# A change to a kernel

A Trainium2 kernel in Tile for eight cores. Each change is traced through the code before it is run; then its result is given, and at the end why.

## The inputs

From the reference program:

~~~python
D_MODEL = 1024
BATCH = 1
SEQ = 512
DEPTH = 4
N_MIXERS = 3
N_MLA_LAYERS = (DEPTH + 2) // 3
N_SWA_LAYERS = (DEPTH + 1) // 3
N_FOX_LAYERS = DEPTH // 3
BLOCK = 128
NEG_INF = -1e30
RMS_EPS = 1e-6
LN_EPS = 1e-5
DEEPNORM_ALPHA = (2 * DEPTH) ** 0.25
DEEPNORM_BETA = (8 * DEPTH) ** -0.25
MLA_HEADS = 16
MLA_NOPE_DIM = 64
MLA_ROPE_DIM = 32
MLA_V_DIM = 64
MLA_Q_RANK = 384
MLA_KV_RANK = 256
ROPE_THETA = 10000.0
MLA_WIDTH = MLA_HEADS * MLA_V_DIM
MLA_IN = MLA_Q_RANK + MLA_KV_RANK + MLA_ROPE_DIM + MLA_WIDTH
SWA_Q_HEADS = 16
SWA_KV_HEADS = 4
SWA_GROUP = SWA_Q_HEADS // SWA_KV_HEADS
SWA_HEAD_DIM = 64
WINDOW = 128
SWA_WIDTH = SWA_Q_HEADS * SWA_HEAD_DIM
SWA_KV_WIDTH = SWA_KV_HEADS * SWA_HEAD_DIM
SWA_IN = 2 * SWA_WIDTH + 2 * SWA_KV_WIDTH
FOX_HEADS = 16
FOX_HEAD_DIM = 64
FOX_WIDTH = FOX_HEADS * FOX_HEAD_DIM
FOX_IN = 4 * FOX_WIDTH + FOX_HEADS
kernel_name = "hybrid_mla_swa_fox_deepnorm"
_drawn_inputs = setup_float32
def setup_float32(seed: int = 0) -> dict:
    key = jax.random.key(0)
    ks = jax.random.split(key, 16)
    def nrm(k, shape, scale):
        return jax.random.normal(k, shape, jnp.float32) * scale
    return {
        "x": nrm(ks[0], (BATCH, SEQ, D_MODEL), 1.0),
        "ln_g": 1.0 + nrm(ks[1], (DEPTH, D_MODEL), 0.02),
        "ln_b": nrm(ks[2], (DEPTH, D_MODEL), 0.02),
        "mla_w_in": nrm(ks[3], (N_MLA_LAYERS, D_MODEL, MLA_IN), D_MODEL ** -0.5),
        "mla_q_norm": 1.0 + nrm(ks[4], (N_MLA_LAYERS, MLA_Q_RANK), 0.02),
        "mla_w_q_up": nrm(ks[5], (N_MLA_LAYERS, MLA_Q_RANK, MLA_HEADS * (MLA_NOPE_DIM + MLA_ROPE_DIM)), MLA_Q_RANK ** -0.5),
        "mla_kv_norm": 1.0 + nrm(ks[6], (N_MLA_LAYERS, MLA_KV_RANK), 0.02),
        "mla_w_kv_up": nrm(ks[7], (N_MLA_LAYERS, MLA_KV_RANK, MLA_HEADS * (MLA_NOPE_DIM + MLA_V_DIM)), MLA_KV_RANK ** -0.5),
        "mla_w_out": nrm(ks[8], (N_MLA_LAYERS, MLA_WIDTH, D_MODEL), DEEPNORM_BETA * MLA_WIDTH ** -0.5),
        "swa_w_in": nrm(ks[9], (N_SWA_LAYERS, D_MODEL, SWA_IN), D_MODEL ** -0.5),
        "swa_sinks": nrm(ks[10], (N_SWA_LAYERS, SWA_Q_HEADS), 0.5),
        "swa_w_out": nrm(ks[11], (N_SWA_LAYERS, SWA_WIDTH, D_MODEL), DEEPNORM_BETA * SWA_WIDTH ** -0.5),
        "fox_w_in": nrm(ks[12], (N_FOX_LAYERS, D_MODEL, FOX_IN), D_MODEL ** -0.5),
        "fox_b_f": jax.random.uniform(ks[13], (N_FOX_LAYERS, FOX_HEADS), jnp.float32, 1.0, 4.0),
        "fox_w_out": nrm(ks[14], (N_FOX_LAYERS, FOX_WIDTH, D_MODEL), DEEPNORM_BETA * FOX_WIDTH ** -0.5),
    }
def setup_float32(seed=0):
    import zlib
    import numpy as np
    out = dict(_drawn_inputs(seed))
    spreads = {}
    factors = {'mla_q_norm': 8.0, 'mla_kv_norm': 8.0, 'swa_sinks': 8.0, 'fox_b_f': 2.877}
    for name, (base, spread) in spreads.items():
        noise = np.random.default_rng([zlib.crc32(name.encode()), seed]).standard_normal(out[name].shape)
        drawn = base * np.exp(spread * noise) if base else spread * noise
        out[name] = jnp.asarray(drawn.astype(out[name].dtype))
    for name, factor in factors.items():
        out[name] = (out[name] * factor).astype(out[name].dtype)
    return out
def setup_inputs():
    return {k: jnp.asarray(v).astype(jnp.bfloat16) for k, v in setup_float32(0).items()}
~~~

## The kernel

This version passes the check below. Parts that the changes do not touch are left out, as marked.

~~~python
import numpy as np
import concourse.bass as bass
from concourse import mybir
BF = mybir.dt.bfloat16
H = mybir.dt.float16
F32 = mybir.dt.float32
ACT = mybir.ActivationFunctionType
OP = mybir.AluOpType
AX = mybir.AxisListType
GROUP = [list(range(8))]
ALPHA = 8 ** 0.25
SHARD = ("core_a", "core_b", "hbm")
NEG = -1e30
def input_shard_spec():
    return {
        "ln_g": (None, SHARD),
        "ln_b": (None, SHARD),
        "mla_w_q_up": (None, None, SHARD),
        "mla_w_kv_up": (None, None, SHARD),
        "mla_w_out": (None, None, SHARD),
        "swa_w_out": (None, None, SHARD),
        "fox_w_out": (None, None, SHARD),
        "swa_sinks": (None, SHARD),
        "fox_b_f": (None, SHARD),
    }
def _bf(a):
    import ml_dtypes
    return np.asarray(a, np.float32).astype(ml_dtypes.bfloat16)
def _consts():
# ... lines 30 to 32 left out
    cb = np.zeros((128, 9, 128), np.float32)
# ... lines 34 to 42 left out
    ch = np.zeros((128, 5, 128), np.float32)
# ... lines 44 to 56 left out
    trig = np.stack(
        [
            np.concatenate([one, cos32, sin32]),
            np.concatenate([cos32, sin32, one]),
            np.tile(cos32, (4, 1)),
            np.tile(sin32, (4, 1)),
# ... lines 63 to 71 left out
    for h in range(16):
        slope = 8.0 * 2.0 ** (-8.0 * (h + 1) / 16)
        def split(v):
            v = np.asarray(v, np.float64)
            out = []
            for _ in range(3):
                t = np.asarray(_bf(v), np.float64)
                out.append(t)
                v = v - t
            return out
        for t, s in enumerate(split(np.full(512, slope))):
            qaug[h, t] = s
# ... lines 84 to 87 left out
    for c in range(8):
# ... lines 89 to 91 left out
        kq[c, :64, 3] = kaug
    return _bf(cb), ch.astype(np.float16), trig.astype(np.float16), _bf(kq)
def kernel(tc, ins, outs):
    nc = tc.nc
    out = outs[0]
    cb_np, ch_np, trig_np, kq_np = _consts()
    cb_d = nc.inline_tensor(cb_np, name="k_cb")
    ch_d = nc.inline_tensor(ch_np, name="k_ch")
    trig_d = nc.inline_tensor(trig_np, name="k_trig")
    kq_d = nc.inline_tensor(kq_np, name="k_kq")
    from contextlib import ExitStack
    with ExitStack() as es:
        cp = es.enter_context(tc.sbuf_pool(name="const", bufs=1))
        wk = es.enter_context(tc.sbuf_pool(name="work", bufs=2))
        pp = es.enter_context(tc.psum_pool(name="psum", bufs=6))
        zp = es.enter_context(tc.psum_pool(name="psumz", bufs=2))
        es.enter_context(nc.allow_low_precision(reason="16-bit matmul operands"))
        es.enter_context(nc.allow_non_contiguous_dma(reason="small parameter vectors"))
        pid_sp = nc.sync.partition_id()
        def bank(dt=F32):
            return pp.tile([128, 512 if dt == F32 else 1024], dt, name="bank")
        ld = nc.sync.dma_start
        nc.scalar.preload_act_table_set("natural_log_exp_and_others")
        x = ins["x"]
        xin = cp.tile([128, 4, 1024], BF, name="xin")
        for hf in range(2):
            ld(out=xin[:, 2 * hf:2 * hf + 2, :],
               in_=x[0, 256 * hf:256 * hf + 256, :].rearrange("(b p) d -> p b d", p=128))
            if hf == 0:
                cb = cp.tile([128, 9, 128], BF, name="cb")
                ld(out=cb[:], in_=cb_d[:, :, :])
        ch = cp.tile([128, 5, 128], H, name="ch")
        ld(out=ch[:], in_=ch_d[:, :, :])
        identb, identh = cb[:, 0, :], ch[:, 0, :]
        onesb = cb[:, 6, :]
        G = cp.tile([128, 2, 8], F32, name="G")
        nc.vector.memset(G[:], 1.0)
        Gb = cp.tile([128, 2, 5], BF, name="Gb")
        lng_b = cp.tile([128, 2, 4], BF, name="lng_b")
        MLA = []
        SW = {}
        FX = {}
        def wslice(name, j, start, n, tag, out_ap=None):
            t = out_ap
            if t is None:
                t = cp.tile([128, 8, n], BF, name=tag)[:]
            ld(out=t, in_=ins[name][j, :, bass.ds(start, n)].rearrange("(k p) n -> p k n", p=128))
            return t
        lr_off = pid_sp * 128
        def load_mla(j):
            w = {}
            w["lr"] = wslice("mla_w_in", j, lr_off, 128, f"wlr{j}")
            w["g"] = wslice("mla_w_in", j, pid_sp * 128 + 672, 128, f"wg{j}")
            qraw = cp.tile([128, 3, 2, 96], BF, name=f"wqr{j}")
            ld(out=qraw[:].rearrange("p r h d -> p r (h d)"),
               in_=ins["mla_w_q_up"][j].rearrange("(r p) n -> p r n", p=128))
            q = cp.tile([128, 2, 3, 128], BF, name=f"wq{j}")
            g = nc.gpsimd
            g.tensor_copy(q[:, 0, :, 0:96], qraw[:, :, 0, :])
            g.tensor_copy(q[:, 0, :, 96:112], qraw[:, :, 0, 80:96])
            g.tensor_copy(q[:, 0, :, 112:128], qraw[:, :, 0, 64:80])
            g.tensor_copy(q[:, 1, :, 64:128], qraw[:, :, 1, 0:64])
            g.tensor_copy(q[:, 1, :, 0:32], qraw[:, :, 1, 64:96])
            g.tensor_copy(q[:, 1, :, 32:48], qraw[:, :, 1, 80:96])
            g.tensor_copy(q[:, 1, :, 48:64], qraw[:, :, 1, 64:80])
            w["q"] = q
            kvraw = cp.tile([128, 2, 256], BF, name=f"wkvr{j}")
            ld(out=kvraw[:], in_=ins["mla_w_kv_up"][j].rearrange("(r p) n -> p r n", p=128))
            kv = cp.tile([128, 2, 2, 2, 64], BF, name=f"wkv{j}")
            for r in range(2):
                g.tensor_copy(kv[:, r], kvraw[:, r, :].rearrange("p (h t d) -> p t h d", h=2, t=2))
            w["kv"] = kv
            w["o"] = cp.tile([128, 8, 128], BF, name=f"wo{j}")
            ld(out=w["o"][:], in_=ins["mla_w_out"][j].rearrange("(k p) n -> p k n", p=128))
            return w
        m0 = load_mla(0)
        for j in range(2):
            ld(out=Gb[:, j, 0:3], in_=ins["mla_q_norm"][j].rearrange("(r p) -> p r", p=128))
            ld(out=Gb[:, j, 3:5], in_=ins["mla_kv_norm"][j].rearrange("(r p) -> p r", p=128))
        ld(out=lng_b[:, 0, :], in_=ins["ln_g"].rearrange("l p -> p l"))
        ld(out=lng_b[:, 1, :], in_=ins["ln_b"].rearrange("l p -> p l"))
        nc.vector.tensor_copy(G[:, :, 0:5], Gb[:])
        pid_v = nc.vector.partition_id()
        gvec = cp.tile([128, 2], F32, name="gvec")
        nc.vector.tensor_copy(gvec[:].unsqueeze(2), G[:, :, bass.ds(pid_v, 1)])
        lnp = cp.tile([128, 2, 4], F32, name="lnp")
        nc.vector.tensor_copy(lnp[:], lng_b[:])
        xo = cp.tile([128, 4, 128], BF, name="xo")
        ld(out=xo[:], in_=x[0, :, bass.ds(pid_sp * 128, 128)].rearrange("(b p) d -> p b d", p=128))
        trig = cp.tile([128, 4, 512], H, name="trig")
        ld(out=trig[:], in_=trig_d[:, :, :])
        sw_q = wslice("swa_w_in", 0, pid_sp * 128, 128, "swq")
        sw_k = cp.tile([128, 8, 2, 64], BF, name="swk")
        kvo = (pid_sp // 2) * 64
        for i in range(2):
            wslice("swa_w_in", 0, kvo + 1024, 64, "", sw_k[:, :, i, :])
        sw_vg = cp.tile([128, 8, 192], BF, name="swvg")
        wslice("swa_w_in", 0, kvo + 1280, 64, "", sw_vg[:, :, 0:64])
        wslice("swa_w_in", 0, pid_sp * 128 + 1536, 128, "", sw_vg[:, :, 64:192])
        sw_o = cp.tile([128, 8, 128], BF, name="swo")
        ld(out=sw_o[:], in_=ins["swa_w_out"][0].rearrange("(k p) n -> p k n", p=128))
        kq_t = cp.tile([128, 4, 512], BF, name="kq_t")
        ld(out=kq_t[:], in_=kq_d[bass.ds(pid_sp, 1), :, :, :].rearrange("a p t s -> (a p) t s"))
        sink_b = cp.tile([128, 2], BF, name="sink_b")
        ld(out=sink_b[:], in_=ins["swa_sinks"][0:1, :].to_broadcast([128, 2]))
        bf_b = cp.tile([128, 2], BF, name="bf_b")
        for i in range(2):
            ld(out=bf_b[:, i:i + 1], in_=ins["fox_b_f"][0:1, 1 - i:2 - i].to_broadcast([128, 1]))
        fx_q = wslice("fox_w_in", 0, pid_sp * 128, 128, "fxq")
        fx_k = wslice("fox_w_in", 0, pid_sp * 128 + 1024, 128, "fxk")
        fx_vg = cp.tile([128, 8, 258], BF, name="fxvg")
        wslice("fox_w_in", 0, pid_sp * 128 + 2048, 128, "", fx_vg[:, :, 0:128])
        wslice("fox_w_in", 0, pid_sp * 128 + 3088, 128, "", fx_vg[:, :, 128:256])
        for i in range(2):
            wslice("fox_w_in", 0, pid_sp * 2 + (3073 - i), 1, "", fx_vg[:, :, 256 + i:257 + i])
        fx_o = cp.tile([128, 8, 128], BF, name="fxo")
        ld(out=fx_o[:], in_=ins["fox_w_out"][0].rearrange("(k p) n -> p k n", p=128))
        m1 = load_mla(1)
        gb_bc = cp.tile([128, 2, 128], BF, name="gb_bc")
        ld(out=gb_bc[:, 0, :], in_=ins["ln_g"][3:4, :].to_broadcast([128, 128]))
        ld(out=gb_bc[:, 1, :], in_=ins["ln_b"][3:4, :].to_broadcast([128, 128]))
        eps = cp.tile([128, 2], F32, name="eps")
        nc.gpsimd.memset(eps[:, 0:1], 1e-6)
        nc.gpsimd.memset(eps[:, 1:2], 1e-5)
        sink = cp.tile([128, 2], F32, name="sink")
        nc.vector.tensor_scalar(sink[:], sink_b[:], 8.0, None, OP.mult)
        fx_qk = cp.tile([128, 4, 512], BF, name="fx_qk")
        nc.gpsimd.memset(fx_qk[:], 0.0)
        nc.gpsimd.memset(fx_qk[64:65, 0, :], 1.0)
        nc.gpsimd.memset(fx_qk[96:97, 0, :], 1.0)
        nc.gpsimd.memset(fx_qk[0:1, 1, :], 1.0)
        nc.gpsimd.memset(fx_qk[32:33, 1, :], 1.0)
        losel = cp.tile([128, 1], F32, name="losel")
        nc.gpsimd.memset(losel[:], 0.0)
        nc.gpsimd.memset(losel[32:33, :], -1.0)
        nc.gpsimd.memset(losel[96:97, :], -1.0)
        LF = cp.tile([128, 4, 2, 128], BF, name="LF")
        nc.gpsimd.memset(LF[:], 0.0)
        ml_qk = [cp.tile([128, 4, 512], H, name=f"ml_qk{j}") for j in range(2)]
        V = [cp.tile([128, 4, 2, 65], H, name=f"V{l}") for l in range(4)]
        for l in range(4):
            nc.gpsimd.memset(V[l][:, :, :, 64:65], 1.0)
        rows = [[cp.tile([128, 512], BF, name=f"rows{j}{hf}") for hf in range(2)] for j in range(2)]
        for j in range(2):
            for hf in range(2):
                nc.gpsimd.memset(rows[j][hf][:], 0.0)
        def gather(pairs, stream):
            with tc.collective(replica_groups=GROUP, shared_outs=[d for d, _, _ in pairs], sems=1,
                               stream=stream) as cc:
                (recv,) = cc.sems
                inc = 0
                for dst, src, pat in pairs:
                    inc += cc.remote_dma_broadcast_einops(dst, src, remote_sem=recv, repeat=pat)
                cc.wait_inc(recv, inc, acquire=[d for d, _, _ in pairs])
        SLOT = "R p f -> S p R f"
        def transpose_x(hf):
            xt = cp.tile([128, 8, 256], BF, name=f"xT0{hf}")
            for b in range(2):
                ps = bank(BF)
                for k in range(8):
                    nc.tensor.transpose(ps[:, k * 128:(k + 1) * 128],
                                        xin[:, 2 * hf + b, k * 128:(k + 1) * 128], identb)
                src = ps[:].rearrange("p (k s) -> p k s", k=8)
                nc.vector.tensor_copy(xt[:, 0:4, b * 128:(b + 1) * 128], src[:, 0:4, :])
                nc.scalar.copy(xt[:, 4:8, b * 128:(b + 1) * 128], src[:, 4:8, :])
            return xt
        def silu(l, hf, src):
            n = src.shape[1]
            gc = wk.tile([128, n, 128], F32, name=f"gc{n}")
            nc.vector.tensor_scalar(gc[:], src, -44.0, None, OP.max)
            e = wk.tile([128, n, 128], F32, name=f"ge{n}")
            nc.scalar.activation(e[:], gc[:], ACT.Exp, scale=-1.0)
            nc.scalar.activation(e[:], e[:], ACT.Ln, bias=1.0)
            sg = wk.tile([128, n, 128], F32, name=f"gs{n}")
            nc.scalar.activation(sg[:], e[:], ACT.Exp, scale=-1.0)
            s = wk.tile([128, n, 128], H, name=f"sg{n}", bufs=4)
            nc.gpsimd.tensor_tensor(s[:], gc[:], sg[:], OP.mult)
            return s
        def attention(l, hf, QK, scale, sg_of, window, klo=None):
            b0 = 2 * hf
            m = wk.tile([128, 2, 2], F32, name="m")
            D = wk.tile([128, 2, 2, 128], BF, name="D")
            def scores(bi, hs, tiles, both):
                b = b0 + bi
                k0 = max(0, b - 1) if window else 0
                W = (b + 1 - k0) * 128
                for h in hs:
# ... lines 279 to 282 left out
                    if window and W == 256:
                        nc.tensor.matmul(ps[:, o:o + 128], identb, cb[:, 3, :], start=False, stop=False)
                    nc.tensor.matmul(ps[:, o + W - 128:o + W], identb, cb[:, 1, :], start=False, stop=True)
                if both:
                    nc.vector.reduce_max(m[:, bi, :], tiles[0][:, 0:2 * W].rearrange("p (h w) -> p h w", h=2),
# ... lines 288 to 292 left out
            if window:
                dm = wk.tile([128, 2, 2], F32, name="dm")
# ... lines 295 to 308 left out
            PT = {}
            def raw(h, grp, ps):
                for gi, (j, q0, n, o) in enumerate(grp):
                    qs = (b0 + q0) * 128
# ... lines 313 to 324 left out
            def shift(h, gi, grp, ps):
                tot = grp[-1][3] + grp[-1][2] * 128
                for j, q0, n, o in grp:
                    nc.tensor.matmul(ps[:, o:o + n * 128], onesb,
                                     D[:, h, q0:q0 + n, :].rearrange("p b s -> p (b s)"),
                                     start=False, stop=True, skip_group_check=True)
                pt = wk.tile([128, 512], H, name=f"pt{h}{gi}")
                nc.scalar.activation(pt[:, 0:tot], ps[:, 0:tot], ACT.Exp, scale=scale)
                for j, q0, n, o in grp:
                    for i in range(n):
                        PT[h, j, q0 + i] = pt[:, o + i * 128:o + (i + 1) * 128]
            mb = wk.tile([128, 2, 2], BF, name="mb")
            def diag(bi, hs):
                if window:
                    nc.vector.tensor_tensor(m[:, bi, :], m[:, bi, :], sink[:], OP.max)
                for h in hs:
                    nc.vector.tensor_scalar(D[:, h, bi, :], identb, m[:, bi, h:h + 1], -1.0, OP.mult, OP.mult)
# ... lines 342 to 354 left out
            else:
                for h in range(2):
# ... lines 357 to 360 left out
                    for gi, grp in enumerate(groups):
                        held.append(bank())
                        raw(h, grp, held[gi])
                    if h == 1:
# ... lines 365 to 367 left out
            r = wk.tile([128, 2, 2], F32, name="r")
            if window:
                nc.vector.tensor_copy(mb[:], m[:])
                nc.vector.tensor_tensor(dm[:], sink[:].unsqueeze(1).to_broadcast([128, 2, 2]), mb[:], OP.subtract)
                nc.scalar.activation(dm[:], dm[:], ACT.Exp, scale=scale)
            yield
            O = bank()
            Ov = O[:, 0:260].rearrange("p (b h d) -> p b h d", b=2, h=2)
            for bi in range(2):
                for h in range(2):
                    js = [j for (hh, j, q) in PT if hh == h and q == bi]
                    for n, j in enumerate(js):
                        nc.tensor.matmul(Ov[:, bi, h, :], PT[h, j, bi], V[l][:, j, h, :],
                                         start=(n == 0), stop=(n == len(js) - 1))
            if window:
                nc.vector.tensor_tensor(r[:], Ov[:, :, :, 64], dm[:], OP.add)
                nc.vector.reciprocal(r[:], r[:])
            else:
                nc.vector.reciprocal(r[:], Ov[:, :, :, 64])
            og = wk.tile([128, 2, 128], H, name="og")
            for bi in range(2):
                sg = sg_of(bi)
                for h in range(2):
                    nc.vector.scalar_tensor_tensor(og[:, bi, h * 64:(h + 1) * 64], Ov[:, bi, h, 0:64],
                                                   r[:, bi, h:h + 1], sg[:, h * 64:(h + 1) * 64],
                                                   OP.mult, OP.mult)
            ps = bank(H)
            for bi in range(2):
                nc.tensor.transpose(ps[:, bi * 128:(bi + 1) * 128], og[:, bi, :], identh)
            oT = wk.tile([128, 256], H, name="oT")
            nc.scalar.copy(oT[:], ps[:, 0:256])
            return oT
        own = {}
        def project_out(l, hf, oT, wo):
            stream = "AB"[hf]
            oall = wk.tile([128, 8, 256], H, name=f"oall{hf}")
            gather([(oall[:], oT[:], SLOT)], stream)
            yield
            z = zp.tile([128, 512], F32, name="z")
            for b in range(2):
                zb = z[:, b * 128:(b + 1) * 128]
                if l == 0:
                    for i in (1, 2):
                        nc.tensor.matmul(zb, ch[:, i, :], xo[:, 2 * hf + b, :], start=(i == 1), stop=False)
                else:
                    for i in (1, 2):
                        nc.tensor.matmul(zb, own[hf][:, b * 128:(b + 1) * 128], ch[:, i, :],
                                         start=(i == 1), stop=False)
                for k in range(8):
                    nc.tensor.matmul(zb, oall[:, k, b * 128:(b + 1) * 128], wo[:, k, :], start=False, stop=(k == 7))
            st = wk.tile([128, 12], F32, name="st")
            for b in range(2):
                nc.vector.bn_stats(st[:, b * 6:(b + 1) * 6], z[:, b * 128:(b + 1) * 128])
            sall = wk.tile([128, 8, 12], F32, name=f"sall{hf}")
            gather([(sall[:], st[:], SLOT)], stream)
            yield
            mv = wk.tile([128, 2, 2], F32, name="mv")
            for b in range(2):
                nc.vector.bn_aggr(mv[:, b, :], sall[:, :, b * 6:(b + 1) * 6])
            rs = wk.tile([128, 2], F32, name="rs")
            nc.scalar.activation(rs[:], mv[:, :, 1], ACT.Ln, bias=eps[:, 1:2])
            nc.scalar.activation(rs[:], rs[:], ACT.Exp, scale=-0.5)
            last = l == 3
            xh = wk.tile([128, 2, 128], F32 if last else H, name="xhl" if last else "xh")
            for b in range(2):
                nc.vector.tensor_scalar(xh[:, b, :], z[:, b * 128:(b + 1) * 128], mv[:, b, 0:1], rs[:, b:b + 1],
                                        OP.subtract, OP.mult)
            if last:
                y = wk.tile([128, 2, 128], BF, name="y")
                nc.vector.tensor_tensor(xh[:], xh[:], gb_bc[:, 0:1, :].to_broadcast([128, 2, 128]), OP.mult)
                nc.vector.tensor_tensor(y[:], xh[:], gb_bc[:, 1:2, :].to_broadcast([128, 2, 128]), OP.add)
                yall = wk.tile([128, 8, 256], BF, name=f"yall{hf}", bufs=1)
                gather([(yall[:], y[:].rearrange("p b d -> p (b d)"), SLOT)], stream)
                yv = yall[:].rearrange("p r (b d) -> p b r d", b=2)
                for b in range(2):
                    ld(out=out[0, hf * 256 + b * 128:hf * 256 + (b + 1) * 128, :].rearrange(
                        "p (r d) -> p r d", r=8), in_=yv[:, b])
                return None
            ps = bank(H)
            for b in range(2):
                nc.tensor.transpose(ps[:, b * 128:(b + 1) * 128], xh[:, b, :], identh)
            xn = wk.tile([128, 256], H, name=f"xn{hf}")
            nc.vector.tensor_scalar(xn[:], ps[:, 0:256], lnp[:, 0, l:l + 1], lnp[:, 1, l:l + 1], OP.mult, OP.add)
            own[hf] = xn
            xt = wk.tile([128, 8, 256], H, name=f"xT{hf}")
            gather([(xt[:], xn[:], SLOT)], stream)
            yield
            return xt
        def mla(l, hf, xt, j, w):
            stream = "AB"[hf]
            s0 = hf * 256
            QK, rw = ml_qk[j], rows[j][hf]
            lr = bank()
            for k in range(8):
                nc.tensor.matmul(lr[:, 0:256], w["lr"][:, k, :], xt[:, k, :], start=(k == 0), stop=(k == 7))
            sq = wk.tile([128, 256], BF, name="sq")
            nc.scalar.activation(sq[:], lr[:, 0:256], ACT.Square)
            pay = wk.tile([128, 512], H, name="pay")
            nc.vector.tensor_scalar(pay[:, 0:256], lr[:, 0:256], gvec[:, j:j + 1], None, OP.mult)
            nc.vector.scalar_tensor_tensor(pay[:, 256:512], lr[:, 0:256], gvec[:, j:j + 1], pay[:, 0:256],
                                           OP.mult, OP.subtract)
            ss = bank()
            nc.tensor.matmul(ss[:, 0:256], onesb, sq[:], start=True, stop=True)
            ssr = wk.tile([1, 512], BF, name="ssr")
            nc.scalar.copy(ssr[:, 0:256], ss[0:1, 0:256])
            nc.vector.tensor_tensor(ssr[:, 256:512], ss[0:1, 0:256], ssr[:, 0:256], OP.subtract)
            call = wk.tile([128, 8, 512], H, name=f"call{hf}", bufs=1)
            gather([(call[:], pay[:], SLOT), (rw[0:8, :], ssr[:], "R p f -> S (R p) f")], stream)
            yield
            gps = bank()
            for b in range(2):
                for k in range(8):
                    nc.tensor.matmul(gps[:, b * 128:(b + 1) * 128], xt[:, k, b * 128:(b + 1) * 128],
                                     w["g"][:, k, :], start=(k == 0), stop=(k == 7))
            sg = silu(l, hf, gps[:, 0:256].rearrange("p (b d) -> p b d", b=2))
            yield
            rp = bank()
            for i in range(2):
                for t in range(2):
                    nc.tensor.matmul(rp[:, i * 256:(i + 1) * 256], cb[:, 7 + i, :], rw[:, t * 256:(t + 1) * 256],
                                     start=(t == 0), stop=(t == 1))
            rms = wk.tile([128, 2, 256], F32, name="rms")
# ... lines 490 to 494 left out
            for b in range(2):
                for t in range(2):
                    nc.tensor.matmul(rc[:, b:b + 1], rw[:, t * 256 + b * 128:t * 256 + (b + 1) * 128],
                                     cb[:, 8, 0:1], start=(t == 0), stop=(t == 1))
            rcs = wk.tile([128, 2], F32, name="rcs")
            nc.scalar.activation(rcs[:], rc[:, 0:2], ACT.Ln, scale=1.0 / 256, bias=eps[:, 0:1])
            nc.scalar.activation(rcs[:], rcs[:], ACT.Exp, scale=-0.5)
            tr = wk.tile([128, 2, 256], F32, name="tr")
            nc.vector.tensor_tensor(tr[:], trig[:, 0:2, s0:s0 + 256],
                                    rms[:, 0:1, :].to_broadcast([128, 2, 256]), OP.mult)
            qp = bank()
            for h in range(2):
                n = 0
                for r in range(3):
                    for t in range(2):
                        nc.tensor.matmul(qp[:, h * 256:(h + 1) * 256], w["q"][:, h, r, :],
                                         call[:, r, t * 256:(t + 1) * 256], start=(n == 0), stop=(n == 5))
                        n += 1
            nc.vector.tensor_tensor(QK[:, 0:2, s0:s0 + 256], qp[:].rearrange("p (h s) -> p h s", h=2), tr[:], OP.mult)
            kp = bank()
            n = 0
            for r in range(2):
                for t in range(2):
                    nc.tensor.matmul(kp[:, 0:256], w["kv"][:, r, 0].rearrange("p h d -> p (h d)"),
                                     call[:, 3 + r, t * 256:(t + 1) * 256], start=(n == 0), stop=(n == 3))
                    n += 1
# ... lines 521 to 528 left out
            ab = wk.tile([128, 2, 256], F32, name="ab")
# ... lines 530 to 544 left out
        def swa(l, hf, xt):
            s0 = hf * 256
            QK = kq_t
            for i, wt in ((0, sw_q), (2, sw_k)):
                ps = bank()
                for k in range(8):
                    lhs = wt[:, k, :] if i == 0 else wt[:, k].rearrange("p a d -> p (a d)")
                    nc.tensor.matmul(ps[:, 0:256], lhs, xt[:, k, :], start=(k == 0), stop=(k == 7))
                for h in range(2):
                    pr = slice(h * 64, (h + 1) * 64)
                    (nc.scalar.copy if h else nc.vector.tensor_copy)(QK[pr, i + h, s0:s0 + 256], ps[pr, 0:256])
            yield
            ps = bank()
            for b in range(2):
                for k in range(8):
                    nc.tensor.matmul(ps[:, b * 192:(b + 1) * 192], xt[:, k, b * 128:(b + 1) * 128],
                                     sw_vg[:, k, :], start=(k == 0), stop=(k == 7))
            pv = ps[:, 0:384].rearrange("p (b d) -> p b d", b=2)
            for h in range(2):
                nc.scalar.copy(V[l][:, 2 * hf:2 * hf + 2, h, 0:64], pv[:, :, 0:64])
            sg = silu(l, hf, pv[:, :, 64:192])
            yield
            oT = yield from attention(l, hf, QK, 0.125, lambda b: sg[:, b, :], True)
            return (yield from project_out(l, hf, oT, sw_o))
        def fox(l, hf, xt):
            s0 = hf * 256
            QK = fx_qk
# ... lines 572 to 578 left out
            f = wk.tile([128, 2, 2], F32, name="f")
            for b in range(2):
                nc.vector.tensor_tensor(f[:, b, :], vps[b][:, 256:258], bf_b[:], OP.add)
            na = wk.tile([128, 2, 2], F32, name="na")
# ... lines 583 to 600 left out
            for i in range(2):
                for h in range(2):
                    pr = slice(h * 64, (h + 1) * 64)
                    (nc.scalar.copy if h else nc.vector.tensor_copy)(QK[pr, 2 * i + h, s0:s0 + 256], qkp[i][pr, 0:256])
            C = bank()
            triones = cb[:, 5:7, :].rearrange("p a s -> p (a s)")
            ops = []
            for jb in range(2 * hf):
                ops += [(jb, t, 0, None) for t in range(2)]
            for t in range(2):
                ops.append((2 * hf, t, 0, triones))
            for t in range(2):
                ops.append((2 * hf + 1, t, 128, cb[:, 5, :]))
            for n, (jb, t, c0, rhs) in enumerate(ops):
                st, sp = n == 0, n == len(ops) - 1
                if rhs is None:
                    for i in range(2):
                        nc.tensor.matmul(C[:, i * 128:(i + 1) * 128], LF[:, jb, t, :], onesb, start=st and i == 0,
                                         stop=False, skip_group_check=True)
                else:
                    nc.tensor.matmul(C[:, c0:256], LF[:, jb, t, :], rhs, start=st, stop=sp, skip_group_check=True)
            chi = wk.tile([128, 256], BF, name="chi")
            nc.scalar.copy(chi[:], C[:, 0:256])
            for h in range(2):
                pr = slice(64 - h * 64, 128 - h * 64)
                nc.vector.scalar_tensor_tensor(QK[pr, 2 + h, s0:s0 + 256], chi[pr, :], losel[pr, 0:1], C[pr, 0:256],
                                               OP.mult, OP.add)
            sgs = []
            for b in range(2):
                nc.scalar.copy(V[l][:, 2 * hf + b, :, 0:64], vps[b][:, 0:128].rearrange("p (h d) -> p h d", h=2))
                sgs.append(silu(l, hf, vps[b][:, 128:256].rearrange("p (o d) -> p o d", o=1)))
            yield
            oT = yield from attention(l, hf, QK, 0.125, lambda b: sgs[b][:, 0, :], False)
            return (yield from project_out(l, hf, oT, fx_o))
        def half(hf):
            xt = transpose_x(hf)
            yield
            for l in range(4):
                if l in (0, 3):
                    xt = yield from mla(l, hf, xt, l // 3, (m0, m1)[l // 3])
                elif l == 1:
                    xt = yield from swa(l, hf, xt)
                else:
                    xt = yield from fox(l, hf, xt)
                yield
        ET = mybir.EngineType
        with tc.manual_schedule(engines={ET.PE, ET.Activation, ET.DVE}):
            gens = [half(0), half(1)]
            lead = 6
            live = [True, True]
            def step(i):
                if live[i]:
                    try:
                        next(gens[i])
                    except StopIteration:
                        live[i] = False
# ... lines 657 to 662 left out
~~~

## The check

Each version is built for the chip and then run in the instruction-level simulator with its race detector on. The run must end, and the outputs must be finite and agree with the reference within bounds. A version can fail by a data race, a semaphore race, a deadlock, NaN or inf, wrong values, a read of memory that it has not written, or a refusal by the build. The simulator fills memory that was never written with NaN and refuses most reads of bytes that still belong to an earlier tile. Tile gives a tile its slot at its first write; tiles of one tag take their slots in the order in which the code first writes them, while other ready work may be reordered; a deadlock over slots is found when the kernel is built.

## Change 1, to the kernel above

~~~diff
--- before.py
+++ after.py
@@ -112,107 +112,126 @@
             return pp.tile([128, 512 if dt == F32 else 1024], dt, name="bank")
         ld = nc.sync.dma_start
         nc.scalar.preload_act_table_set("natural_log_exp_and_others")
-        x = ins["x"]
-        xin = cp.tile([128, 4, 1024], BF, name="xin")
-        for hf in range(2):
-            ld(out=xin[:, 2 * hf:2 * hf + 2, :],
-               in_=x[0, 256 * hf:256 * hf + 256, :].rearrange("(b p) d -> p b d", p=128))
-            if hf == 0:
-                cb = cp.tile([128, 9, 128], BF, name="cb")
-                ld(out=cb[:], in_=cb_d[:, :, :])
-        ch = cp.tile([128, 5, 128], H, name="ch")
-        ld(out=ch[:], in_=ch_d[:, :, :])
-        identb, identh = cb[:, 0, :], ch[:, 0, :]
-        onesb = cb[:, 6, :]
-        G = cp.tile([128, 2, 8], F32, name="G")
-        nc.vector.memset(G[:], 1.0)
-        Gb = cp.tile([128, 2, 5], BF, name="Gb")
-        lng_b = cp.tile([128, 2, 4], BF, name="lng_b")
-        MLA = []
-        SW = {}
-        FX = {}
+        later = []
+        def sync_after(dma, ins):
+            if ins is not None:
+                tc.add_manual_dep(dma.ins, ins.name,
+                                  mybir.DependencyInfo(mybir.DependencyClass.Sync, mybir.DependencyReason.DATA),
+                                  reason="keeps the DMA queues free for the exchange")
         def wslice(name, j, start, n, tag, out_ap=None):
             t = out_ap
             if t is None:
                 t = cp.tile([128, 8, n], BF, name=tag)[:]
-            ld(out=t, in_=ins[name][j, :, bass.ds(start, n)].rearrange("(k p) n -> p k n", p=128))
-            return t
-        lr_off = pid_sp * 128
-        def load_mla(j):
+            return t, lambda: ld(
+                out=t, in_=ins[name][j, :, bass.ds(start, n)].rearrange("(k p) n -> p k n", p=128))
+        def wout(name, j, tag):
+            t = cp.tile([128, 8, 128], BF, name=tag)
+            return t, lambda: ld(out=t[:], in_=ins[name][j].rearrange("(k p) n -> p k n", p=128))
+        x = ins["x"]
+        xin = cp.tile([128, 4, 1024], BF, name="xin")
+        def load_x(hf):
+            ld(out=xin[:, 2 * hf:2 * hf + 2, :],
+               in_=x[0, 256 * hf:256 * hf + 256, :].rearrange("(b p) d -> p b d", p=128))
+        def mla_loads(j):
             w = {}
-            w["lr"] = wslice("mla_w_in", j, lr_off, 128, f"wlr{j}")
-            w["g"] = wslice("mla_w_in", j, pid_sp * 128 + 672, 128, f"wg{j}")
+            w["lr"], l_lr = wslice("mla_w_in", j, pid_sp * 128, 128, f"wlr{j}")
+            w["g"], l_g = wslice("mla_w_in", j, pid_sp * 128 + 672, 128, f"wg{j}")
             qraw = cp.tile([128, 3, 2, 96], BF, name=f"wqr{j}")
-            ld(out=qraw[:].rearrange("p r h d -> p r (h d)"),
-               in_=ins["mla_w_q_up"][j].rearrange("(r p) n -> p r n", p=128))
-            q = cp.tile([128, 2, 3, 128], BF, name=f"wq{j}")
-            g = nc.gpsimd
-            g.tensor_copy(q[:, 0, :, 0:96], qraw[:, :, 0, :])
-            g.tensor_copy(q[:, 0, :, 96:112], qraw[:, :, 0, 80:96])
-            g.tensor_copy(q[:, 0, :, 112:128], qraw[:, :, 0, 64:80])
-            g.tensor_copy(q[:, 1, :, 64:128], qraw[:, :, 1, 0:64])
-            g.tensor_copy(q[:, 1, :, 0:32], qraw[:, :, 1, 64:96])
-            g.tensor_copy(q[:, 1, :, 32:48], qraw[:, :, 1, 80:96])
-            g.tensor_copy(q[:, 1, :, 48:64], qraw[:, :, 1, 64:80])
-            w["q"] = q
             kvraw = cp.tile([128, 2, 256], BF, name=f"wkvr{j}")
-            ld(out=kvraw[:], in_=ins["mla_w_kv_up"][j].rearrange("(r p) n -> p r n", p=128))
-            kv = cp.tile([128, 2, 2, 2, 64], BF, name=f"wkv{j}")
-            for r in range(2):
-                g.tensor_copy(kv[:, r], kvraw[:, r, :].rearrange("p (h t d) -> p t h d", h=2, t=2))
-            w["kv"] = kv
-            w["o"] = cp.tile([128, 8, 128], BF, name=f"wo{j}")
-            ld(out=w["o"][:], in_=ins["mla_w_out"][j].rearrange("(k p) n -> p k n", p=128))
-            return w
-        m0 = load_mla(0)
+            def l_q():
+                return ld(out=qraw[:].rearrange("p r h d -> p r (h d)"),
+                          in_=ins["mla_w_q_up"][j].rearrange("(r p) n -> p r n", p=128))
+            def l_kv():
+                return ld(out=kvraw[:], in_=ins["mla_w_kv_up"][j].rearrange("(r p) n -> p r n", p=128))
+            q = w["q"] = cp.tile([128, 2, 3, 128], BF, name=f"wq{j}")
+            kv = w["kv"] = cp.tile([128, 2, 2, 2, 64], BF, name=f"wkv{j}")
+            def prep():
+                g = nc.gpsimd
+                g.tensor_copy(q[:, 0, :, 0:96], qraw[:, :, 0, :])
+                g.tensor_copy(q[:, 0, :, 96:112], qraw[:, :, 0, 80:96])
+                g.tensor_copy(q[:, 0, :, 112:128], qraw[:, :, 0, 64:80])
+                g.tensor_copy(q[:, 1, :, 64:128], qraw[:, :, 1, 0:64])
+                g.tensor_copy(q[:, 1, :, 0:32], qraw[:, :, 1, 64:96])
+                g.tensor_copy(q[:, 1, :, 32:48], qraw[:, :, 1, 80:96])
+                g.tensor_copy(q[:, 1, :, 48:64], qraw[:, :, 1, 64:80])
+                for r in range(2):
+                    g.tensor_copy(kv[:, r], kvraw[:, r, :].rearrange("p (h t d) -> p t h d", h=2, t=2))
+            w["o"], l_o = wout("mla_w_out", j, f"wo{j}")
+            return w, dict(lr=l_lr, g=l_g, q=l_q, kv=l_kv, prep=prep, o=l_o)
+        cb = cp.tile([128, 9, 128], BF, name="cb")
+        ch = cp.tile([128, 5, 128], H, name="ch")
+        trig = cp.tile([128, 4, 512], H, name="trig")
+        xo = cp.tile([128, 4, 128], BF, name="xo")
+        G = cp.tile([128, 2, 8], F32, name="G")
+        Gb = cp.tile([128, 2, 5], BF, name="Gb")
+        lng_b = cp.tile([128, 2, 4], BF, name="lng_b")
+        m0, l0 = mla_loads(0)
+        m1, l1 = mla_loads(1)
+        ld(out=cb[:, 0, :], in_=cb_d[:, 0, :])
+        load_x(0)
+        l0["lr"]()
         for j in range(2):
             ld(out=Gb[:, j, 0:3], in_=ins["mla_q_norm"][j].rearrange("(r p) -> p r", p=128))
             ld(out=Gb[:, j, 3:5], in_=ins["mla_kv_norm"][j].rearrange("(r p) -> p r", p=128))
+        ld(out=cb[:, 1:9, :], in_=cb_d[:, 1:9, :])
+        load_x(1)
+        l0["g"]()
+        l0["q"]()
+        l0["kv"]()
+        ld(out=trig[:], in_=trig_d[:, :, :])
+        ld(out=ch[:], in_=ch_d[:, :, :])
+        later.append(lambda: ld(
+            out=xo[:], in_=x[0, :, bass.ds(pid_sp * 128, 128)].rearrange("(b p) d -> p b d", p=128)))
+        later.append(l0["o"])
+        identb, identh = cb[:, 0, :], ch[:, 0, :]
+        onesb = cb[:, 6, :]
+        sw_q, f = wslice("swa_w_in", 0, pid_sp * 128, 128, "swq")
+        later.append(f)
+        sw_k = cp.tile([128, 8, 2, 64], BF, name="swk")
+        kvo = (pid_sp // 2) * 64
+        sw_vg = cp.tile([128, 8, 192], BF, name="swvg")
+        for i in range(2):
+            later.append(wslice("swa_w_in", 0, kvo + 1024, 64, "", sw_k[:, :, i, :])[1])
+        later.append(wslice("swa_w_in", 0, kvo + 1280, 64, "", sw_vg[:, :, 0:64])[1])
+        later.append(wslice("swa_w_in", 0, pid_sp * 128 + 1536, 128, "", sw_vg[:, :, 64:192])[1])
+        kq_t = cp.tile([128, 4, 512], BF, name="kq_t")
+        later.append(lambda: ld(
+            out=kq_t[:], in_=kq_d[bass.ds(pid_sp, 1), :, :, :].rearrange("a p t s -> (a p) t s")))
+        sink_b = cp.tile([128, 2], BF, name="sink_b")
+        bf_b = cp.tile([128, 2], BF, name="bf_b")
+        sw_o, f = wout("swa_w_out", 0, "swo")
+        later.append(f)
+        fx_vg = cp.tile([128, 8, 258], BF, name="fxvg")
+        later.append(wslice("fox_w_in", 0, pid_sp * 128 + 2048, 128, "", fx_vg[:, :, 0:128])[1])
+        later.append(wslice("fox_w_in", 0, pid_sp * 128 + 3088, 128, "", fx_vg[:, :, 128:256])[1])
+        for i in range(2):
+            later.append(wslice("fox_w_in", 0, pid_sp * 2 + (3073 - i), 1, "", fx_vg[:, :, 256 + i:257 + i])[1])
+        fx_q, f = wslice("fox_w_in", 0, pid_sp * 128, 128, "fxq")
+        later.append(f)
+        fx_k, f = wslice("fox_w_in", 0, pid_sp * 128 + 1024, 128, "fxk")
+        later.append(f)
+        fx_o, f = wout("fox_w_out", 0, "fxo")
+        later.append(f)
+        gb_bc = cp.tile([128, 2, 128], BF, name="gb_bc")
+        later += [l1["q"], l1["kv"], l1["lr"], l1["g"], l1["o"]]
         ld(out=lng_b[:, 0, :], in_=ins["ln_g"].rearrange("l p -> p l"))
         ld(out=lng_b[:, 1, :], in_=ins["ln_b"].rearrange("l p -> p l"))
+        ld(out=sink_b[:], in_=ins["swa_sinks"][0:1, :].to_broadcast([128, 2]))
+        for i in range(2):
+            ld(out=bf_b[:, i:i + 1], in_=ins["fox_b_f"][0:1, 1 - i:2 - i].to_broadcast([128, 1]))
+        ld(out=gb_bc[:, 0, :], in_=ins["ln_g"][3:4, :].to_broadcast([128, 128]))
+        ld(out=gb_bc[:, 1, :], in_=ins["ln_b"][3:4, :].to_broadcast([128, 128]))
+        nc.vector.memset(G[:], 1.0)
         nc.vector.tensor_copy(G[:, :, 0:5], Gb[:])
         pid_v = nc.vector.partition_id()
         gvec = cp.tile([128, 2], F32, name="gvec")
         nc.vector.tensor_copy(gvec[:].unsqueeze(2), G[:, :, bass.ds(pid_v, 1)])
         lnp = cp.tile([128, 2, 4], F32, name="lnp")
-        nc.vector.tensor_copy(lnp[:], lng_b[:])
-        xo = cp.tile([128, 4, 128], BF, name="xo")
-        ld(out=xo[:], in_=x[0, :, bass.ds(pid_sp * 128, 128)].rearrange("(b p) d -> p b d", p=128))
-        trig = cp.tile([128, 4, 512], H, name="trig")
-        ld(out=trig[:], in_=trig_d[:, :, :])
-        sw_q = wslice("swa_w_in", 0, pid_sp * 128, 128, "swq")
-        sw_k = cp.tile([128, 8, 2, 64], BF, name="swk")
-        kvo = (pid_sp // 2) * 64
-        for i in range(2):
-            wslice("swa_w_in", 0, kvo + 1024, 64, "", sw_k[:, :, i, :])
-        sw_vg = cp.tile([128, 8, 192], BF, name="swvg")
-        wslice("swa_w_in", 0, kvo + 1280, 64, "", sw_vg[:, :, 0:64])
-        wslice("swa_w_in", 0, pid_sp * 128 + 1536, 128, "", sw_vg[:, :, 64:192])
-        sw_o = cp.tile([128, 8, 128], BF, name="swo")
-        ld(out=sw_o[:], in_=ins["swa_w_out"][0].rearrange("(k p) n -> p k n", p=128))
-        kq_t = cp.tile([128, 4, 512], BF, name="kq_t")
-        ld(out=kq_t[:], in_=kq_d[bass.ds(pid_sp, 1), :, :, :].rearrange("a p t s -> (a p) t s"))
-        sink_b = cp.tile([128, 2], BF, name="sink_b")
-        ld(out=sink_b[:], in_=ins["swa_sinks"][0:1, :].to_broadcast([128, 2]))
-        bf_b = cp.tile([128, 2], BF, name="bf_b")
-        for i in range(2):
-            ld(out=bf_b[:, i:i + 1], in_=ins["fox_b_f"][0:1, 1 - i:2 - i].to_broadcast([128, 1]))
-        fx_q = wslice("fox_w_in", 0, pid_sp * 128, 128, "fxq")
-        fx_k = wslice("fox_w_in", 0, pid_sp * 128 + 1024, 128, "fxk")
-        fx_vg = cp.tile([128, 8, 258], BF, name="fxvg")
-        wslice("fox_w_in", 0, pid_sp * 128 + 2048, 128, "", fx_vg[:, :, 0:128])
-        wslice("fox_w_in", 0, pid_sp * 128 + 3088, 128, "", fx_vg[:, :, 128:256])
-        for i in range(2):
-            wslice("fox_w_in", 0, pid_sp * 2 + (3073 - i), 1, "", fx_vg[:, :, 256 + i:257 + i])
-        fx_o = cp.tile([128, 8, 128], BF, name="fxo")
-        ld(out=fx_o[:], in_=ins["fox_w_out"][0].rearrange("(k p) n -> p k n", p=128))
-        m1 = load_mla(1)
-        gb_bc = cp.tile([128, 2, 128], BF, name="gb_bc")
-        ld(out=gb_bc[:, 0, :], in_=ins["ln_g"][3:4, :].to_broadcast([128, 128]))
-        ld(out=gb_bc[:, 1, :], in_=ins["ln_b"][3:4, :].to_broadcast([128, 128]))
         eps = cp.tile([128, 2], F32, name="eps")
         nc.gpsimd.memset(eps[:, 0:1], 1e-6)
         nc.gpsimd.memset(eps[:, 1:2], 1e-5)
+        l0["prep"]()
+        nc.vector.tensor_copy(lnp[:], lng_b[:])
         sink = cp.tile([128, 2], F32, name="sink")
         nc.vector.tensor_scalar(sink[:], sink_b[:], 8.0, None, OP.mult)
         fx_qk = cp.tile([128, 4, 512], BF, name="fx_qk")
@@ -235,7 +254,7 @@
         for j in range(2):
             for hf in range(2):
                 nc.gpsimd.memset(rows[j][hf][:], 0.0)
-        def gather(pairs, stream):
+        def gather(pairs, stream, made):
             with tc.collective(replica_groups=GROUP, shared_outs=[d for d, _, _ in pairs], sems=1,
                                stream=stream) as cc:
                 (recv,) = cc.sems
@@ -243,6 +262,8 @@
                 for dst, src, pat in pairs:
                     inc += cc.remote_dma_broadcast_einops(dst, src, remote_sem=recv, repeat=pat)
                 cc.wait_inc(recv, inc, acquire=[d for d, _, _ in pairs])
+            if later:
+                sync_after(later.pop(0)(), made.ins)
         SLOT = "R p f -> S p R f"
         def transpose_x(hf):
             xt = cp.tile([128, 8, 256], BF, name=f"xT0{hf}")
@@ -395,13 +416,14 @@
             for bi in range(2):
                 nc.tensor.transpose(ps[:, bi * 128:(bi + 1) * 128], og[:, bi, :], identh)
             oT = wk.tile([128, 256], H, name="oT")
-            nc.scalar.copy(oT[:], ps[:, 0:256])
-            return oT
+            made = nc.scalar.copy(oT[:], ps[:, 0:256])
+            return oT, made
         own = {}
-        def project_out(l, hf, oT, wo):
+        def project_out(l, hf, oT_oi, wo):
             stream = "AB"[hf]
+            oT, oT_made = oT_oi
             oall = wk.tile([128, 8, 256], H, name=f"oall{hf}")
-            gather([(oall[:], oT[:], SLOT)], stream)
+            gather([(oall[:], oT[:], SLOT)], stream, oT_made)
             yield
             z = zp.tile([128, 512], F32, name="z")
             for b in range(2):
@@ -417,9 +439,9 @@
                     nc.tensor.matmul(zb, oall[:, k, b * 128:(b + 1) * 128], wo[:, k, :], start=False, stop=(k == 7))
             st = wk.tile([128, 12], F32, name="st")
             for b in range(2):
-                nc.vector.bn_stats(st[:, b * 6:(b + 1) * 6], z[:, b * 128:(b + 1) * 128])
+                made = nc.vector.bn_stats(st[:, b * 6:(b + 1) * 6], z[:, b * 128:(b + 1) * 128])
             sall = wk.tile([128, 8, 12], F32, name=f"sall{hf}")
-            gather([(sall[:], st[:], SLOT)], stream)
+            gather([(sall[:], st[:], SLOT)], stream, made)
             yield
             mv = wk.tile([128, 2, 2], F32, name="mv")
             for b in range(2):
@@ -435,9 +457,9 @@
             if last:
                 y = wk.tile([128, 2, 128], BF, name="y")
                 nc.vector.tensor_tensor(xh[:], xh[:], gb_bc[:, 0:1, :].to_broadcast([128, 2, 128]), OP.mult)
-                nc.vector.tensor_tensor(y[:], xh[:], gb_bc[:, 1:2, :].to_broadcast([128, 2, 128]), OP.add)
+                made = nc.vector.tensor_tensor(y[:], xh[:], gb_bc[:, 1:2, :].to_broadcast([128, 2, 128]), OP.add)
                 yall = wk.tile([128, 8, 256], BF, name=f"yall{hf}", bufs=1)
-                gather([(yall[:], y[:].rearrange("p b d -> p (b d)"), SLOT)], stream)
+                gather([(yall[:], y[:].rearrange("p b d -> p (b d)"), SLOT)], stream, made)
                 yv = yall[:].rearrange("p r (b d) -> p b r d", b=2)
                 for b in range(2):
                     ld(out=out[0, hf * 256 + b * 128:hf * 256 + (b + 1) * 128, :].rearrange(
@@ -447,10 +469,10 @@
             for b in range(2):
                 nc.tensor.transpose(ps[:, b * 128:(b + 1) * 128], xh[:, b, :], identh)
             xn = wk.tile([128, 256], H, name=f"xn{hf}")
-            nc.vector.tensor_scalar(xn[:], ps[:, 0:256], lnp[:, 0, l:l + 1], lnp[:, 1, l:l + 1], OP.mult, OP.add)
+            made = nc.vector.tensor_scalar(xn[:], ps[:, 0:256], lnp[:, 0, l:l + 1], lnp[:, 1, l:l + 1], OP.mult, OP.add)
             own[hf] = xn
             xt = wk.tile([128, 8, 256], H, name=f"xT{hf}")
-            gather([(xt[:], xn[:], SLOT)], stream)
+            gather([(xt[:], xn[:], SLOT)], stream, made)
             yield
             return xt
         def mla(l, hf, xt, j, w):
@@ -470,9 +492,9 @@
             nc.tensor.matmul(ss[:, 0:256], onesb, sq[:], start=True, stop=True)
             ssr = wk.tile([1, 512], BF, name="ssr")
             nc.scalar.copy(ssr[:, 0:256], ss[0:1, 0:256])
-            nc.vector.tensor_tensor(ssr[:, 256:512], ss[0:1, 0:256], ssr[:, 0:256], OP.subtract)
+            made = nc.vector.tensor_tensor(ssr[:, 256:512], ss[0:1, 0:256], ssr[:, 0:256], OP.subtract)
             call = wk.tile([128, 8, 512], H, name=f"call{hf}", bufs=1)
-            gather([(call[:], pay[:], SLOT), (rw[0:8, :], ssr[:], "R p f -> S (R p) f")], stream)
+            gather([(call[:], pay[:], SLOT), (rw[0:8, :], ssr[:], "R p f -> S (R p) f")], stream, made)
             yield
             gps = bank()
             for b in range(2):
@@ -641,6 +663,8 @@
                 elif l == 1:
                     xt = yield from swa(l, hf, xt)
                 else:
+                    if hf == 1:
+                        l1["prep"]()
                     xt = yield from fox(l, hf, xt)
                 yield
         ET = mybir.EngineType
~~~

### Trace

1. Hunks in order.
 - Preamble: loads become closures. `wslice` and `wout` now return a tile and a lambda. cb, x, trig, ch, Gb, lng_b and small vectors load at once; 21 loads go into the list `later`. Tiles in `cp` keep their shapes.
 - `l0["prep"]()` and the lnp copy move down.
 - `gather` takes `made`; after the collective it pops one entry of `later`, runs it, and adds a Sync edge from `made.ins`.
 - `attention` returns `(oT, made)`; `project_out` unpacks it; every gather caller passes its producer.
 - `half`: `l1["prep"]()` runs before fox of half 1.

2. Are the immediate loads complete for the first readers? `ld(out=cb[:, 0, :], ...)` precedes `transpose_x`, which reads only identb. `ld(out=cb[:, 1:9, :], ...)` gives onesb and the rest. `load_x(0)` and `load_x(1)` cover xin blocks 0 to 3. Gb receives columns 0:3 and 3:5 for both j, and G is memset before its copy. lng_b, sink_b, bf_b and gb_bc are loaded above their readers. `l0["q"]()` and `l0["kv"]()` precede `l0["prep"]()`. Closed by those lines.

3. Do the closures capture the right values? `f` is rebound, but the function object itself is appended, not a lambda over `f`. `wslice` builds each lambda in its own call frame, so `t`, `start` and `n` are fixed; `out_ap` slices use `i` eagerly. In `mla_loads`, qraw and kvraw belong to the frame of that j. `later.append(l0["o"])` is a plain object. Nothing is wrong with binding.

4. The order of `later` by index: 0 xo, 1 l0.o, 2 swq, 3 and 4 the two sw_k halves, 5 sw_vg[0:64], 6 sw_vg[64:192], 7 kq_t, 8 swo, 9 and 10 fx_vg, 11 and 12 its two single columns, 13 fxq, 14 fxk, 15 fxo, 16 l1.q, 17 l1.kv, 18 l1.lr, 19 l1.g, 20 l1.o. That is 21 entries.

 Gathers per half: mla has call plus oall, sall, xT, which is 4; swa 3; fox 3; the last mla 4. That is 14, or 28 for both halves, so the list is emptied eventually. The matter is when, because a reader traced before its load has no earlier write to depend on.

5. Layer 0. Is xo loaded before `ch[:, i, :], xo[:, 2 * hf + b, :]`? Half 0's call gather pops index 0, well before. Is `wo` for layer 0 loaded? Half 0's oall gather is at least the second pop overall, and the matmuls with `wo[:, k, :]` follow it in the text. Half 1 is later. Closed by the `gather` call standing above the z matmuls.

6. Layer 1, half 0. How many pops have occurred when `swa` starts? Call N the generator segment in which half 0 first enters `swa`. Going backwards through the printed yields:
 - N-1 only resumes `project_out`, returns xt and reaches the loop's `yield`;
 - N-2 starts after the sall yield and issues the xT gather;
 - N-3 starts after the oall yield and issues the sall gather;
 - N-4 starts after the attention yield before `O = bank()` and issues the oall gather.
 The call gather is in segment 2. Half 0 therefore contributes 4 pops.

 Half 1's contribution depends on the driver. `lead = 6` and `step(i)` are printed; the loop, lines 657 to 662, is left out. On the name's plain sense, one half is six segments ahead. When half 0 runs N, half 1 has finished about N-6 segments. Its own oall gather lies in N-4, so it has contributed only the call gather.

 Total: 4 + 1 = 5 pops, indices 0 to 4. swq and both sw_k halves are thus written before segment N.

7. Segment N: `(nc.scalar.copy if h else nc.vector.tensor_copy)(QK[pr, i + h, s0:s0 + 256], ps[pr, 0:256])` with `QK = kq_t`. Has kq_t been loaded? It is index 7, and only 0 to 4 have run. So the projected q and k are written into kq_t first, and the later `ld(out=kq_t[:], ...)` covers all 4 slots and 512 columns, overwriting them with the constants. The order is fixed by trace order (a write after a write), so it is no race; it would lose half 0's k for half 1's scores, a wrong-value fault, unless something stops the run sooner.

8. Segment N+1: `nc.tensor.matmul(ps[:, b * 192:(b + 1) * 192], xt[...], sw_vg[:, k, :], ...)`. It reads all 192 columns of sw_vg. Who has written them? Columns 0:64 come from index 5 and 64:192 from index 6. `sw_vg` has no memset or other writer. Between N and N+1 half 1 runs at most one segment, reaching N-5 or at best just that; the oall gather in N-4 is still ahead. Half 0's segment N holds no gather. The count stays at 5, so neither DMA has been emitted and the matmul reads bytes no instruction wrote before it.

9. Does that hinge on the hidden driver? Suppose no lag at all: half 1 would have at most 4 pops when half 0 reaches N, 8 in total, indices 0 to 7, and everything for `swa` would be just in time. Any lag reaching past half 1's last gathers breaks it: with sw_vg needing 7 pops by N+1, half 1 must have passed its sall gather. A lag of six segments does not allow this. If half 1 were the leader, the same count applies with the roles swapped. The hidden yields lie before N-4, so they do not shift this count. The five-pop figure needs only N-6 at least 2, and segments 1, 2, 3, one ending at the attention yield, then N-4 make N at least 9.

10. Remaining places, briefly. The Sync edge from `made` to the load cannot close a cycle by itself: `made` precedes the gather and never reads the loaded tile. Its engines are ScalarE and VectorE, the load is on the SP queue. `l1["prep"]()` before half 1's fox needs indices 16 and 17; by then half 1 has 7 gathers and half 0 at least 10, so 17 pops or more, a tight figure, but it comes after step 8. SBUF use hardly changes.

11. Weighing. The deferred list gives one load per gather while layer 1 needs three more loads than have been popped when the leading half arrives. The first read this strikes is `sw_vg[:, k, :]` in half 0's segment N+1, never written at that point; the kq_t overwrite of step 7 is met in its results only afterwards, through the scores. The doubt left is the unseen driver loop. The forecast is a read of memory never written.

Verdict before the run: it reads memory that it has not written, or goes out of bounds (chance of passing: 6 in 100).

### Result

The version read memory that it had not written, or went out of bounds.

~~~text
concourse.bass_interp.WorkerFailure: Worker process crashed during simulation: 1 (exit code 1), 2 (exit code 1), 3 (exit code 1), 4 (exit code 1), 5 (exit code 1), 6 (exit code 1), 7 (exit code 1), 8 (exit code 1)
Worker 1 raised RuntimeError: Attempt to read data for sbuf tensor wqr1_126 (id: 23) accessed memory that's uninitialized
(The other workers' errors are in this exception's `raised`, and on stderr.)
~~~

## Trying a fix

The message names `wqr1_126`, the `qraw` tile of `mla_loads(1)`, read in `l1["prep"]()`. Its only load, `l1["q"]`, is entry 16 of `later`, so 17 gathers must be traced first. Half 1 brings 7 by its fox; half 0 brings 7 from layers 0 and 1 plus only those already passed in layers 2 and 3, likely fewer than three. The Pool copies then have no writer to wait for, so they can run before the `sw_vg` read of step 8. `later.pop(0)()`, one load per gather, sets this off. A repair must trace each load before its first reader. Emptying the list down to a fixed length at each layer's entry does so for `kq_t`, `sw_vg`, the fox weights and layer 3 alike; prep needs a guard too.

~~~diff
--- before.py
+++ after.py
@@ -119,4 +119,8 @@
                                   mybir.DependencyInfo(mybir.DependencyClass.Sync, mybir.DependencyReason.DATA),
                                   reason="keeps the DMA queues free for the exchange")
+        latest = []
+        def due(left):
+            while len(later) > left:
+                sync_after(later.pop(0)(), latest[0])
         def wslice(name, j, start, n, tag, out_ap=None):
             t = out_ap
@@ -263,4 +267,5 @@
                     inc += cc.remote_dma_broadcast_einops(dst, src, remote_sem=recv, repeat=pat)
                 cc.wait_inc(recv, inc, acquire=[d for d, _, _ in pairs])
+            latest[:] = [made.ins]
             if later:
                 sync_after(later.pop(0)(), made.ins)
@@ -659,4 +664,8 @@
             yield
             for l in range(4):
+                due((21, 12, 5, 0)[l])
+                if "prep" in l1 and (l == 3 or (l == 2 and hf == 1)):
+                    due(3)
+                    l1.pop("prep")()
                 if l in (0, 3):
                     xt = yield from mla(l, hf, xt, l // 3, (m0, m1)[l // 3])
@@ -664,6 +673,4 @@
                     xt = yield from swa(l, hf, xt)
                 else:
-                    if hf == 1:
-                        l1["prep"]()
                     xt = yield from fox(l, hf, xt)
                 yield
~~~

Of 21 entries, lengths 12, 5 and 0 leave entries 0 to 8, 0 to 15 and all of them traced before layers 1, 2 and 3. Length 3 puts `l1["q"]` and `l1["kv"]` before prep, which runs once and before any layer 3 read. No tile is added. The new risk is several loads waiting on one `made`; each such edge points to an earlier instruction, so no cycle follows. A second fault hidden in left-out lines remains possible. Chance of passing: 85 in 100.

The patched version passed the check.

The run confirms that with the added guards no read lacks its load; the patched version was not run on a chip. It cures the fault under any lag, since each load is traced before its readers. It gives up the pace of one load per gather: at a layer's entry several loads share one `made`. Neither the guards for `sw_vg` and `kq_t` nor the prep guard was tested alone. That half 0 brings "fewer than three" more gathers was a guess at left-out lines, but the message of change 1 implies it: a seventeenth gather traced before prep would have placed the load of `wqr1` before its copies.

## Why change 1 failed

A load traced after its reader cannot order that reader: with no earlier write in trace order, no dependency holds the copies. The rule comes from the code and the message.

The engines that `tc.manual_schedule` lists do not include Pool, and `cc.wait_inc` here only announces a count and holds no engine, so nothing in a gather need hold the copies back until the load has landed.

The original kernel was protected by `load_mla(1)`, which issued each load before its copies. A chip would be harmed (not run): the layer 3 weights would be built from stale SBUF.

The trace in hindsight. The outcome was reached through the right mechanism but the wrong buffer. Steps 6 to 8 decided it, resting on the unseen driver. Step 10 dismissed the reported read: "half 0 at least 10, so 17 pops or more" is false. Only 7 for half 0 follow from the printed lines if it leads, and the message implies at most 16 in total. Entry 17 would need 18 pops anyway. Step 11's "The first read this strikes is `sw_vg[:, k, :]`" is false: `wqr1` was reported. The result does not settle whether `sw_vg` or `kq_t` came too late. The patched version has traced entries 0 to 8 when either half enters `swa`, so neither fault remains there.

To carry over. When up-front loads become a queue drained at later events, count for every reader, helper copies on an engine outside the manual schedule included, how many events are traced before it against its load's place in the queue.
